# A change to a kernel

A Trainium2 kernel in raw Bass. Each change is traced through the code before it is run; then its result is given, and at the end why.

## The inputs

From the reference program:

~~~python
D_MODEL = 2048
BATCH = 1
SEQ = 256
DEPTH = 1
HEAD_DIM = 128
N_MLSTM_HEADS = D_MODEL // 2 // HEAD_DIM
N_RET_HEADS = D_MODEL // 2 // HEAD_DIM
D_MLSTM = N_MLSTM_HEADS * HEAD_DIM
D_RET = N_RET_HEADS * HEAD_DIM
D_MIX = D_MLSTM + D_RET
D_PROJ = 4 * D_MLSTM + 2 * N_MLSTM_HEADS + 4 * D_RET
CHUNK = 128
CONV_WIDTH = 4
ROPE_BASE = 10000.0
D_FF = -(-(8 * D_MODEL) // (3 * 256)) * 256
NORM_EPS = 1e-6
kernel_name = "hybrid_mlstm_retention_sandwich_block"
SPLITS = list(np.cumsum([D_MLSTM, D_MLSTM, D_MLSTM, D_MLSTM, N_MLSTM_HEADS, N_MLSTM_HEADS, D_RET, D_RET, D_RET]))
_drawn_inputs = setup_inputs
def setup_inputs(seed: int = 0) -> dict:
    key = jax.random.key(seed)
    ks = jax.random.split(key, 20)
    f32 = jnp.float32
    def nrm(k, shape, scale):
        return jax.random.normal(k, shape, f32) * scale
    def gain(k, shape):
        return 1.0 + 0.02 * jax.random.normal(k, shape, f32)
    x = jax.random.normal(ks[0], (BATCH, SEQ, D_MODEL), f32)
    start = jax.random.randint(ks[1], (BATCH, 1), 0, 1024, dtype=jnp.int32)
    positions = (start + jnp.arange(SEQ, dtype=jnp.int32)[None, :]).astype(jnp.int32)
    b_fgate = jnp.linspace(3.0, 6.0, N_MLSTM_HEADS, dtype=f32)[None, :] + nrm(ks[7], (DEPTH, N_MLSTM_HEADS), 0.01)
    return {
        "x": x,
        "positions": positions,
        "g_mix_pre": gain(ks[2], (DEPTH, D_MODEL)),
        "w_in": nrm(ks[3], (DEPTH, D_MODEL, D_PROJ), D_MODEL ** -0.5),
        "conv_w": nrm(ks[4], (DEPTH, CONV_WIDTH, 2 * D_MLSTM), CONV_WIDTH ** -0.5),
        "conv_b": nrm(ks[5], (DEPTH, 2 * D_MLSTM), 0.02),
        "b_igate": nrm(ks[6], (DEPTH, N_MLSTM_HEADS), 0.1),
        "b_fgate": b_fgate,
        "g_mlstm_head": gain(ks[8], (DEPTH, D_MLSTM)),
        "g_ret_head": gain(ks[9], (DEPTH, D_RET)),
        "w_out": nrm(ks[10], (DEPTH, D_MIX, D_MODEL), D_MIX ** -0.5),
        "g_mix_post": gain(ks[11], (DEPTH, D_MODEL)),
        "g_ffn_pre": gain(ks[12], (DEPTH, D_MODEL)),
        "w_gate": nrm(ks[13], (DEPTH, D_MODEL, D_FF), D_MODEL ** -0.5),
        "w_up": nrm(ks[14], (DEPTH, D_MODEL, D_FF), D_MODEL ** -0.5),
        "w_down": nrm(ks[15], (DEPTH, D_FF, D_MODEL), D_FF ** -0.5),
        "g_ffn_post": gain(ks[16], (DEPTH, D_MODEL)),
    }
def setup_inputs(seed=0):
    import zlib
    import numpy as np
    out = dict(_drawn_inputs(seed))
    spreads = {}
    factors = {'conv_b': 2.695,
     'b_igate': 148.377,
     'g_mlstm_head': 57.431,
     'g_ret_head': 48.551,
     'g_mix_post': 3.541,
     'g_ffn_pre': 3.496,
     'g_ffn_post': 53.543}
    for name, (base, spread) in spreads.items():
        noise = np.random.default_rng([zlib.crc32(name.encode()), seed]).standard_normal(out[name].shape)
        drawn = base * np.exp(spread * noise) if base else spread * noise
        out[name] = __import__('jax').numpy.asarray(drawn.astype(out[name].dtype))
    for name, factor in factors.items():
        out[name] = (out[name] * factor).astype(out[name].dtype)
    return out
~~~

## The kernel

This version passes the check below. Parts that the changes do not touch are left out, as marked.

~~~python
import math
from contextlib import ExitStack
import numpy as np
import concourse.bass as bass
from concourse import mybir
ALU = mybir.AluOpType
ACT = mybir.ActivationFunctionType
F32 = mybir.dt.float32
F32R = mybir.dt.float32r
I32 = mybir.dt.int32
P = 128
SEQ = 256
D = 2048
HD = 128
HEADS = 8
DH = HEADS * HD
D_FF = 5632
KT = D // P
KF = D_FF // P
TT = SEQ // P
CONV = 4
EPS = 1e-6
SCALE = HD ** -0.5
COL_RET = 4 * DH + 2 * HEADS
SUB = 1024
RAW_CHUNKS = 4
AHEAD = 4
R_V = 0
R_IN = R_V + 4
R_OUT = R_IN + 12
R_FF = R_OUT + 4
FF_GROUPS = D_FF // 512
FF_FIRST = 8 * (R_FF + 2)
SEVEN = (2, 4, 6)
class Plan:
    def __init__(self, units):
        self.units = units
        self.size = [4 if kind == "S" else 2 for kind in units]
        self.base = [sum(self.size[:n]) for n in range(len(units) + 1)]
        self.subs = self.base[-1]
        self.after_seven = self.base[units.rindex("S") + 1]
# ... lines 42 to 51 stand in the diff
E_OUT = E_IN + 24
E_FF = E_OUT + 4
E_DOWN = E_FF
# ... lines 55 to 59 left out
LOG_GAMMA = [math.log(1.0 - 2.0 ** (-5.0 - h)) for h in range(HEADS)]
S_SQ, S_VAR, S_SD, S_RSTD = 0, 2, 4, 6
S_PSQ, S_PSUM, S_PBIAS, S_PSD, S_PRSTD = 8, 16, 18, 20, 22
# ... lines 63 to 76 stand in the diff
    return R_IN + 3 * group + 2
X_PIECES = (slice(0, 1024), slice(1024, 2048))
SPLIT_TILES = 4
# ... lines 80 to 83 left out
def head_at(rnd, s, first):
    for group in range(4):
        n, odd = divmod(8 * (rnd - gate_round(group)) + s - first, 2)
# ... lines 87 to 92 left out
FREE = (2, 4, 6, 8)
# ... lines 94 to 98 left out
    rnd, s = rnd - (lag > s), (s - lag) % 8
    if R_IN <= rnd < R_OUT:
        order = wide_order(rnd)
        ends = [order.index((u, 3)) for u in range(2)] if order else (3, 7)
# ... lines 103 to 105 left out
def hybrid_layer(nc, x, positions, g_mix_pre, w_in, conv_w, conv_b, b_igate, b_fgate, g_mlstm_head,
                 g_ret_head, w_out, g_mix_post, g_ffn_pre, w_gate, w_up, w_down, g_ffn_post,
                 inv_freq, out):
    with ExitStack() as ctx:
        def sb(name, shape, dt=F32, stack=ctx):
            return stack.enter_context(nc.sbuf_tensor(name, shape, dt))
        def sem(name):
            return ctx.enter_context(nc.semaphore(name))
        raw = sb("raw", [P, RAW_CHUNKS, 2 * SUB])
        w_hi = sb("w_hi", [P, AHEAD, SUB], F32R)
        w_lo = sb("w_lo", [P, AHEAD, SUB], F32R)
        resid = sb("resid", [P, TT, D])
        columns = sb("columns", [P, 2, P])
        ident, coef = columns[:, 0, :], columns[:, 1, :]
        stat = sb("stat", [P, S_HEAD + 2 * S_HEAD_COLS])
# ... lines 121 to 166 left out
        sb("two_tiles", [P, 2, 2 * SEQ], stack=spare)
        part = sb("part", [P, 4, 512], stack=spare)
        spare.close()
# ... lines 170 to 183 stand in the diff
            if j == 2:
                return s_third[:, 1, 0:2, :], s_third[:, 1, 2:4, :]
            return s_lo12(j), s_lo34[:, j]
        def seven_blocks(piece, q):
            blocks = raw[:, q, :].rearrange("p (a c) -> p a c", c=512)
            return (blocks[:, 1:3, :], blocks[:, 3:4, :], blocks[:, 0::2, :], blocks[:, 1::2, :])[piece]
        def slot_blocks(w, slot, piece):
            return w[:, slot, :].rearrange("p (a c) -> p a c", c=512)[:, 0:1 if piece == 1 else 2, :]
# ... lines 192 to 199 left out
        bank = ctx.enter_context(nc.psum_tensor("bank", [P, 8, 512], F32))
        B_S, B_PV, B_T = 4, 5, 7
# ... lines 202 to 204 left out
        def raw_sub(rnd, s):
            order = wide_order(rnd)
            if order:
                u, q = order[s]
                return q, raw[:, q, :].rearrange("p (k c) -> p k c", c=512)[:, :, 256 * u:256 * u + 256]
            return s // 2, raw[:, s // 2, (s % 2) * SUB:(s % 2 + 1) * SUB]
        def part_of(w, rnd, s):
            part = w[:, s % AHEAD, :]
# ... lines 213 to 216 left out
            return bank[:, 4 + h // 2, (h % 2) * SEQ:(h % 2 + 1) * SEQ]
        def pv_out(a):
# ... lines 219 to 224 stand in the diff
        t2_ready = sem("t2_ready")
        t14_ready = sem("t14_ready")
        p1_out = sem("p1_out")
        part_step = sem("part_step")
        part_done = sem("part_done")
        up_sum = sem("up_sum")
        gate_sum = sem("gate_sum")
        raw_full = [sem(f"raw_full{n}") for n in range(RAW_CHUNKS)]
        hi_done = sem("hi_done")
        lo_done = sem("lo_done")
        sub_done = sem("sub_done")
        acc_free = sem("acc_free")
# ... lines 237 to 246 left out
        sq_done = sem("sq_done")
        var_ready = sem("var_ready")
        bias_ready = sem("bias_ready")
        sd_ready = sem("sd_ready")
        resid_ready = sem("resid_ready")
# ... lines 252 to 286 left out
        tile_full = sem("tile_full")
# ... lines 288 to 296 left out
        ff_lo = sem("ff_lo")
# ... lines 298 to 303 left out
        V_POST2 = V_NORM2 + 1
# ... lines 305 to 308 left out
        Q_POST2 = Q_NORM2 + TT
        CHUNKS = 4
        OUT_PARTS = 4
        def pair_of(group, part, u):
            return 4 * group + 2 * part + u
        block = ctx.enter_context(nc.Block())
        @block.sync
        def _(sp):
            def load(rnd, q, src, wait=True, free=FREE, counted=None):
                if wait:
                    sp.wait_ge(lo_done, (8 * rnd if counted is None else counted) - 8 + free[q])
                k = src.shape[1]
                sp.dma_start(raw[:, q, :].rearrange("p (k c) -> p k c", k=k), src)\
                  .then_inc(raw_full[q], 16)
            def rows(w, k0, n, col, width):
                return w[k0 * P:(k0 + n) * P, bass.ds(col, width)].rearrange("(k p) c -> p k c", p=P)
# ... lines 325 to 354 left out
            with sp.Fori(0, 2) as kind:
                with sp.Fori(0, 2) as half:
                    for n, part in enumerate((0, 1, 3)):
                        for q in range(4):
                            col = COL_RET * kind + 512 * half + part * DH
# ... lines 360 to 367 left out
            with sp.Fori(1, 4) as g:
                for q in range(4):
                    load(g + R_OUT, q, rows(w_out, 4 * q, 4, 512 * g, 512))
# ... lines 371 to 381 stand in the diff
            for n in range(4):
                unit_rows(1, n, FF_FIRST - 8 + FREE[n])
            with sp.Fori(1, FF_GROUPS - 1) as i:
                second_half(i)
# ... lines 386 to 395 stand in the diff
                    cols = slice(c * D // OUT_PARTS, (c + 1) * D // OUT_PARTS)
                    sp.dma_start(out[0, t * P:(t + 1) * P, cols], resid[:, t, cols]).then_inc(stored, 16)
            sp.wait_ge(stored, 16 * TT * OUT_PARTS)
        @block.gpsimd
        def _(pool):
# ... lines 401 to 419 left out
            for h in range(HEADS):
                pool.wait_ge(decay_ready, HEADS + h + 1)
                for c in (0, 2):
                    block_ = decay[:, h, c * P:(c + 1) * P]
                    ins = pool.affine_select(block_, block_, [[1, P]], ALU.is_ge, 0.0, base=0,
                                             channel_multiplier=-1)
# ... lines 426 to 447 stand in the diff
                act.activation(stat[:, S_SPARE + 1:S_SPARE + 2], stat[:, S_SPARE:S_SPARE + 1], ACT.Sqrt)
            def hi(rnd, s, first=False):
                if first:
# ... lines 451 to 453 left out
                if not first:
                    act.wait_ge(raw_full[chunk], 16 * (rnd + 1))
# ... lines 456 to 460 left out
            def ahead(rnd, s):
                act.wait_ge(sub_done, 8 * rnd + s + 1)
                hi(rnd, s + AHEAD)
# ... lines 464 to 620 left out
            def squares(pair, g, t, count, dump=B_S):
                act.wait_ge(sq_done, count + TT * g + t)
                act.activation(bank[:, dump, :], acc(pair)[:, t, :], ACT.Square,
                               accum_out=stat[:, S_PSQ + 4 * t + g:S_PSQ + 4 * t + g + 1])\
                   .then_inc(sq_done, 1)
            def post_root(t, count, norm):
                last_root(stat[:, S_PSD + t:S_PSD + t + 1], t, 3, count + TT * 3 + t + 1, TT + norm)
            def last_squares(t, subs, results, count, dump, pair):
                if t == 0:
                    act.wait_ge(tile_full, results)
                else:
                    act.wait_ge(sub_done, subs)
                squares(pair, 3, t, count, dump)
                post_root(t, count, results)
# ... lines 635 to 678 left out
            def gate_silu(i):
                for t in range(TT):
                    act.wait_ge(gate_sum, 2 * i + (t - 1))
                    act.activation(part[:, 2 * t, :], part[:, 2 * t, :], ACT.Silu,
                                   scale=stat[:, S_RSTD + t:S_RSTD + t + 1]).then_inc(silu_done, 1)
            def turned_hi(i, b0):
                act.wait_ge(ffT_full, i + 1)
                for b in range(2):
                    act.activation(ffT[:, bass.ds(4 * i + 2 * b, 2), 0:SEQ],
                                   bank[:, b0 + b, :].rearrange("p (k c) -> p k c", c=SEQ),
                                   ACT.Copy).then_inc(ff_hi, 1)
            for s in range(AHEAD, 8):
                ahead(R_FF, s)
                if s in (4, 5):
                    act.wait_ge(resid_ready, TT * CHUNKS)
                    act.activation(mixed[:, s - 4, :], resid[:, s - 4, :], ACT.Square,
                                   accum_out=stat[:, S_SQ + s - 4:S_SQ + s - 3]).then_inc(sq_done, 1)
                if s == 6:
                    root(stat[:, S_SD:S_SD + 2], stat[:, S_VAR:S_VAR + 2], 2 * HEADS + 1)
            for s in range(AHEAD):
                ahead(R_FF + 1, s)
                if s == 0:
# ... lines 701 to 730 stand in the diff
                    if m == 1 and not first:
                        first_product(i - 1, FULL, c0)
                    unit_hi(i, odd, plan, m)
                    if m == 0 and first:
                        act.wait_ge(s_summed, 3)
                        for j in range(3):
                            act.activation(s_upper(j), s_sum[:, j], ACT.Copy).then_inc(s_rounded, 1)
# ... lines 738 to 741 left out
            ff_group(1, True, first=True)
            with act.Fori(1, FF_GROUPS // 2) as j:
# ... lines 744 to 775 stand in the diff
            def link(ins):
                steps[0] += 1
                ins.then_inc(dve_step, 1)
                dve.wait_ge(dve_step, steps[0])
            def lo(rnd, s):
                rnd, s = rnd + s // 8, s % 8
                dve.wait_ge(hi_done, 8 * rnd + s + 1)
# ... lines 783 to 1044 left out
            def emptied(pair, dst, gain, g, squares0):
                for t in range(TT):
                    dve.wait_ge(sq_done, squares0 + TT * g + t + 1)
                    ins = dve.tensor_tensor(dst[:, t, 512 * g:512 * (g + 1)], acc(pair)[:, t, :],
# ... lines 1049 to 1056 left out
            def last_columns(dst, gain, squares0, t, sd_count, pair):
                dve.wait_ge(sq_done, squares0 + TT * 3 + t + 1)
                link(dve.tensor_tensor(dst[:, t, 3 * 512:D], acc(pair)[:, t, :], gain[:, 3 * 512:D],
                                       ALU.mult))
                dve.wait_ge(sd_ready, sd_count + t)
                link(dve.reciprocal(stat[:, S_PRSTD + t:S_PRSTD + t + 1],
                                    stat[:, S_PSD + t:S_PSD + t + 1]))
            def add_result(src, t, c0, c1):
                dve.scalar_tensor_tensor(resid[:, t, c0:c1], src[:, t, c0:c1],
                                         stat[:, S_PRSTD + t:S_PRSTD + t + 1], resid[:, t, c0:c1],
                                         ALU.mult, ALU.add).then_inc(resid_ready, 1)
# ... lines 1068 to 1113 left out
            def token_norms():
                dve.wait_ge(sq_done, Q_NORM2 + TT)
                dve.tensor_scalar(stat[:, S_VAR:S_VAR + 2], stat[:, S_SQ:S_SQ + 2], 1.0 / D, EPS,
                                  ALU.mult, ALU.add).then_inc(var_ready, 1)
                dve.wait_ge(sd_ready, V_NORM2)
                dve.reciprocal(stat[:, S_RSTD:S_RSTD + 2], stat[:, S_SD:S_SD + 2]).then_inc(norm2_ready, 1)
            def first_gated():
                dve.wait_ge(sub_done, FF_FIRST)
                for t in range(TT):
                    dve.wait_ge(silu_done, t + 1)
# ... lines 1124 to 1139 stand in the diff
                    dve.wait_ge(silu_done, 2 * i + (t + 1))
                    dve.scalar_tensor_tensor(ff(t), ff(t), stat[:, S_RSTD + t:S_RSTD + t + 1],
                                             part[:, 2 * t, :], ALU.mult, ALU.mult).then_inc(ff_ready, 1)
            def turned_lo(i, b0):
                for b in range(2):
                    dve.wait_ge(ff_hi, 2 * i + (b + 1))
                    two_tiles = ffT[:, bass.ds(4 * i + 2 * b, 2), :]
                    dve.tensor_tensor(two_tiles[:, :, SEQ:2 * SEQ],
                                      bank[:, b0 + b, :].rearrange("p (k c) -> p k c", c=SEQ),
                                      two_tiles[:, :, 0:SEQ].bitcast(F32), ALU.subtract).then_inc(ff_lo, 1)
            def seven_sums(j):
# ... lines 1151 to 1159 left out
                dve.tensor_tensor(s_sum[:, j, 3], a12, s_sum[:, j, 1], ALU.subtract).then_inc(s_summed, 1)
            def seven_lo(j):
                dve.wait_ge(s_rounded, j + 1)
                dve.wait_ge(sub_done, FF_FIRST - 8 + SEVEN[j] + 1)
                for dst, n in zip(s_lower(j), (0, 2)):
                    dve.tensor_tensor(dst, s_sum[:, j, n:n + 2], s_upper(j)[:, n:n + 2].bitcast(F32),
# ... lines 1166 to 1188 stand in the diff
                dve.tensor_tensor(u4, p1, p6, ALU.add).then_inc(part_step, 1)
                dve.wait_ge(part_step, 2 * i - 1)
                dve.tensor_tensor(u3, u4, p7, ALU.add).then_inc(part_step, 1)
                dve.wait_ge(part_step, 2 * i)
                dve.tensor_tensor(u4, u4, p5, ALU.add).then_inc(part_done, 1)
                dve.tensor_tensor(x, u3, p5, ALU.add).then_inc(part_done, 1)
            def ff_group(i, odd, plan=FULL, first=False):
                c0, s0 = sum_banks(odd)
# ... lines 1197 to 1222 left out
            ff_group(1, True, first=True)
            with dve.Fori(1, FF_GROUPS // 2) as j:
# ... lines 1225 to 1263 stand in the diff
                return pe.matmul(out_, lhsT, rhs, start=start, stop=stop, skip_group_check=True)
            def transposed(src, t, b, bank_of):
# ... lines 1266 to 1271 left out
            def sub_columns(rnd, s, act_T, pair, quarter):
                pe.wait_ge(lo_done, 8 * rnd + s + 1)
                slot = s % AHEAD
# ... lines 1275 to 1300 left out
            def sub_tokens(count, slot, act_T, pair, k0, last, tiles=range(TT), w_hi=w_hi, w_lo=w_lo):
                pe.wait_ge(lo_done, count)
                for j in range(2):
                    k, w = k0 + j, slice(512 * j, 512 * (j + 1))
                    for t in tiles:
# ... lines 1306 to 1308 left out
                        mm(bank[:, 2 * pair + t, :], hi_x, w_lo[:, slot, w], False, False)
                        ins = mm(bank[:, 2 * pair + t, :], lo_x, w_hi[:, slot, w], False, k == last)
                if TT - 1 in tiles:
                    ins.then_inc(sub_done, 1)
                return ins
            def last_subs(rnd, first, subs, act_T, pair):
                for t in range(TT):
                    for s in range(first, subs):
                        ins = sub_tokens(rnd + s + 1, (rnd + s) % AHEAD, act_T, pair, 2 * s,
                                         2 * subs - 1, (t,))
                    if t == 0:
                        ins.then_inc(tile_full, 1)
            def keep_clock(products, b):
                for _ in range(products):
                    mm(bank[:, b, 0:P], probs[:, 0:P], probs[:, 0:P], True, True)
            def value_products(e, k, t):
                pe.wait_ge(lo_done, 16 * e + k + 1)
                slot = k % AHEAD
# ... lines 1327 to 1519 left out
            for s in range(AHEAD, 8):
                pe.wait_ge(xT_lo, KT + 2 * T0_TILES + 2 * (s - AHEAD) + 2)
                ff_sub(0, 0, s)
            pe.wait_ge(acc_free, E_FF + 2)
            for s in range(8):
                ff_sub(0, 1, s)
            def products(b, act_hi, act_lo, slot, c, first):
                w = slice(512 * c, 512 * (c + 1))
# ... lines 1528 to 1582 stand in the diff
def kernel(**inputs):
    import concourse.bacc as bacc
# ... lines 1585 to 1601 left out
~~~

## The check

Each version is built for the chip and then run in the instruction-level simulator with its race detector on. The run must end, and the outputs must be finite and agree with the reference within bounds. A version can fail by a data race, a semaphore race, a deadlock, NaN or inf, wrong values, a read of memory that it has not written, or a refusal by the build. The simulator fills memory that was never written with NaN and refuses most reads of bytes that still belong to an earlier tile. The race detector takes semaphore waits and drains, with what follows from them, as order. Queue order serves between TensorE's matmuls and transposes, except in the row-tile case below; on another engine it does not order a compute instruction's write after an earlier compute instruction's read, whatever the distance. It also counts as data races, when nothing orders them, two engines on one PSUM bank and 32-partition quadrant, reads included; two matmuls from different row tiles of one tiling mode into one bank and quadrant; and two Pool instructions in which different Q7 cores both read or both write the same 16 partitions, the cores being counted from each operand's start partition. A wait on an engine's compute instruction covers its earlier compute instructions. Most reads of SBUF or PSUM bytes last written under another tensor's name are refused, padding included.

## Change 1, to the kernel above

~~~diff
--- before.py
+++ after.py
@@ -42,10 +42,12 @@
         self.pieces = [(n, piece) for n in range(len(units)) for piece in range(self.size[n])]
 FULL = Plan("RRSRSRSR")
 FINAL = Plan("RRSRSRRR")
+DOWN = Plan("RRSRSRSRSRSRSRSRSRSRRR")
+LAST_HALF = Plan(DOWN.units)
+LAST_HALF.pieces[-4:] = [(20, 0), (21, 0), (20, 1), (21, 1)]
+DOWN_SEVEN = [n for n in range(KF // 2) if DOWN.units[n] == "S"]
 DOWN_FIRST = FF_FIRST + (FF_GROUPS - 2) * FULL.subs + FINAL.subs
-R_DOWN = R_FF + 2 * FF_GROUPS
-DOWN_SUBS = KF // 2
-N_SUBS = DOWN_FIRST + 4 * DOWN_SUBS
+N_SUBS = DOWN_FIRST + 2 * DOWN.subs
 SPLIT_OUT = AHEAD
 T0_TILES = 8
 E_IN = 2
@@ -63,14 +65,28 @@
 S_SPARE = 24
 S_HEAD, S_HEAD_COLS = 32, 16
 H_DEN, H_RECIP, H_SQ, H_VAR, H_SD, H_RSTD, H_SCALE = range(0, 14, 2)
+def down_half(i):
+    return i - FF_GROUPS if isinstance(i, int) and i >= FF_GROUPS else None
 def ff_base(i):
+    if down_half(i) is not None:
+        return DOWN_FIRST + DOWN.subs * down_half(i)
     return FULL.subs * i + (FF_FIRST - FULL.subs)
+def chunk_of(i, n):
+    return (n if down_half(i) is None else KF // 2 * down_half(i) + n) % 4
+def up_arrived(i, n):
+    if down_half(i) is not None:
+        return 16 * (2 * FF_GROUPS - 1 + (KF // 2 * down_half(i) + n) // 4)
+    return 32 * i + 16 * (n // 4 - 1)
+def sums_index(i, n):
+    if down_half(i) is not None:
+        return 3 * FF_GROUPS - 4 + len(DOWN_SEVEN) * down_half(i) + DOWN_SEVEN.index(n)
+    return 3 * i + (SEVEN.index(n) - 3)
 def sum_banks(odd):
     return (4, 0) if odd else (0, 4)
-def ff_slot(odd, m):
+def ff_slot(i, odd, m):
+    if down_half(i) is not None:
+        return (ff_base(i) + m) % AHEAD
     return (m + (0 if odd else FULL.subs)) % AHEAD
-def down_slot(n):
-    return (DOWN_FIRST + n) % AHEAD
 def event_of(rnd, unit):
     return E_IN + 2 * (rnd - R_IN) + unit
 def gate_round(group):
@@ -170,14 +186,20 @@
         ffn = ExitStack()
         ffT = sb("ffT", [P, KF, 2 * SEQ], F32R, stack=ffn)
         last = ExitStack()
-        ff_out = sb("ff_out", [P, TT, D], stack=last)
+        ff_out = sb("ff_out", [P, TT, D // 2], stack=last)
         g_post2 = sb("g_post2", [P, D], stack=last)
+        down_part = sb("down_part", [P, 4, 512], stack=last)
+        d_ops = sb("d_ops", [P, 2, 2, 4, P], F32R, stack=last)
+        d_whole = sb("d_whole", [P, 2, SEQ], stack=last)
+        d_sum = sb("d_sum", [P, 4, P], stack=last)
         last.close()
         h2T = sb("h2T", [P, KT, 2 * SEQ], F32R, stack=ffn)
         s_hi = sb("s_hi", [P, 2, 4, P], F32R, stack=ffn)
         ctx.callback(ffn.close)
-        def ff(t):
-            return part[:, 2 * t + 1, :]
+        def parts(i):
+            return part if down_half(i) is None else down_part
+        def ff(t, i=0):
+            return parts(i)[:, 2 * t + 1, :]
         def s_upper(j):
             return s_hi[:, j] if j < 2 else s_third[:, 0]
         def s_lower(j):
@@ -219,6 +241,9 @@
             return bank[:, B_PV + a % 2, 0:TT * (HD + 1)].rearrange("p (t c) -> p t c", t=TT)
         raw_up = [sem(f"raw_up{n}") for n in range(RAW_CHUNKS)]
         s_summed = sem("s_summed")
+        d_step = sem("d_step")
+        d_rounded = sem("d_rounded")
+        d_ready = sem("d_ready")
         s_rounded = sem("s_rounded")
         s_ready = sem("s_ready")
         t3_ready = sem("t3_ready")
@@ -371,11 +396,13 @@
             for n, w in enumerate((w_gate, w_up)):
                 for q in range(4):
                     load(R_FF + n, q, rows(w, 4 * q, 4, 0, 512))
-            def unit_rows(i, n, freed):
+            def unit_rows(i, n, freed, sources=None):
                 sp.wait_ge(lo_done, freed)
-                for w, half, full in ((w_up, 0, raw_up), (w_gate, 1, raw_full)):
-                    sp.dma_start(raw[:, n % 4, SUB * half:SUB * (half + 1)].rearrange("p (k c) -> p k c", k=2),
-                                 rows(w, 2 * n, 2, 512 * i, 512)).then_inc(full[n % 4], 16)
+                q = chunk_of(i, n)
+                up, gate = sources or ((w_up, 512 * i), (w_gate, 512 * i))
+                for (w, col), half, full in ((up, 0, raw_up), (gate, 1, raw_full)):
+                    sp.dma_start(raw[:, q, SUB * half:SUB * (half + 1)].rearrange("p (k c) -> p k c", k=2),
+                                 rows(w, 2 * n, 2, col, 512)).then_inc(full[q], 16)
             def second_half(i):
                 for n in range(4, 8):
                     unit_rows(i, n, ff_base(i) + FULL.base[n - 3])
@@ -386,10 +413,12 @@
                 for n in range(4):
                     unit_rows(i + 1, n, ff_base(i) + FULL.base[n + 5])
             second_half(FF_GROUPS - 1)
-            for n in range(4 * KF // 4):
-                g, k = divmod(n, KF // 4)
-                load(R_DOWN + n // 4, n % 4, rows(w_down, 4 * k, 4, 512 * g, 512),
-                     counted=DOWN_FIRST + 8 * (n // 4))
+            ends = [ff_base(FF_GROUPS - 1) + FINAL.base[n + 1] for n in range(4, 8)]
+            for half, (up_col, gate_col) in enumerate(((512, 0), (1024, 1536))):
+                i = FF_GROUPS + half
+                ends += [ff_base(i) + DOWN.base[n + 1] for n in range(KF // 2)]
+                for n in range(KF // 2):
+                    unit_rows(i, n, ends[KF // 2 * half + n], ((w_down, up_col), (w_down, gate_col)))
             for t in range(TT):
                 for c in range(OUT_PARTS):
                     sp.wait_ge(resid_ready, TT * CHUNKS + OUT_PARTS * t + c + 1)
@@ -426,22 +455,44 @@
                 ins.then_inc(masked, 1)
             pool.wait_ge(probs_ready, 2 * HEADS)
             pool.dma_start(g_post1[:], g_mix_post[0:1, :].partition_broadcast(P)).then_inc(post_in, 16)
-            def weight_sums(i, j):
-                n = SEVEN[j]
-                b12, b22, b11, b21 = (raw[:, n % 4, 512 * c:512 * (c + 1)] for c in range(4))
-                pool.wait_ge(raw_up[n % 4], 32 * i + 16 * (n // 4 - 1))
+            def weight_sums(i, n, plan, between=None):
+                q, made = chunk_of(i, n), sums_index(i, n)
+                b12, b22, b11, b21 = (raw[:, q, 512 * c:512 * (c + 1)] for c in range(4))
+                pool.wait_ge(raw_up[q], up_arrived(i, n))
                 pool.tensor_tensor(b12, b22, b12, ALU.subtract).then_inc(t3_ready, 1)
-                pool.wait_ge(t2_ready, 3 * i + (j - 2))
+                if between:
+                    between()
+                pool.wait_ge(t2_ready, made + 1)
                 pool.tensor_tensor(b22, b22, b11, ALU.subtract).then_inc(t14_ready, 1)
-                pool.wait_ge(lo_done, ff_base(i) + (FULL.base[n] + 2))
+                pool.wait_ge(lo_done, ff_base(i) + (plan.base[n] + 2))
                 pool.tensor_tensor(b21, b21, b11, ALU.subtract).then_inc(t14_ready, 1)
             with pool.Fori(1, FF_GROUPS - 1) as i:
-                for j in range(3):
-                    weight_sums(i, j)
-            for j in range(2):
-                weight_sums(FF_GROUPS - 1, j)
+                for n in SEVEN:
+                    weight_sums(i, n, FULL)
+            for n in SEVEN[:2]:
+                weight_sums(FF_GROUPS - 1, n, FINAL)
             pool.wait_ge(sub_done, DOWN_FIRST)
             pool.dma_start(g_post2[:], g_ffn_post[0:1, :].partition_broadcast(P)).then_inc(post_in, 16)
+            def token_sums(d, n):
+                a11, a21 = d_whole[:, 0, 0:P], d_whole[:, 0, P:SEQ]
+                a12, a22 = d_whole[:, 1, 0:P], d_whole[:, 1, P:SEQ]
+                if d:
+                    pool.wait_ge(d_step, 5 * d)
+                    pool.wait_ge(d_ready, d)
+                pool.tensor_tensor(d_whole[:], ffT[:, 2 * n:2 * n + 2, 0:SEQ].bitcast(F32),
+                                   ffT[:, 2 * n:2 * n + 2, SEQ:2 * SEQ].bitcast(F32), ALU.add).then_inc(d_step, 1)
+                pool.wait_ge(d_step, 5 * d + 1)
+                pool.tensor_tensor(d_sum[:, 0], a21, a22, ALU.add).then_inc(d_step, 1)
+                pool.tensor_tensor(d_sum[:, 2], a11, a21, ALU.subtract).then_inc(d_step, 1)
+                pool.wait_ge(d_step, 5 * d + 2)
+                pool.tensor_tensor(d_sum[:, 1], d_sum[:, 0], a11, ALU.subtract).then_inc(d_step, 1)
+                pool.wait_ge(d_step, 5 * d + 4)
+                pool.tensor_tensor(d_sum[:, 3], a12, d_sum[:, 1], ALU.subtract).then_inc(d_step, 1)
+            pool.wait_ge(ff_lo, 2 * FF_GROUPS - 2)
+            for half in range(2):
+                for c, n in enumerate(DOWN_SEVEN):
+                    d = len(DOWN_SEVEN) * half + c
+                    weight_sums(FF_GROUPS + half, n, DOWN, between=lambda: token_sums(d, n))
         @block.scalar
         def _(act):
             def square_root_table():
@@ -701,30 +752,29 @@
                     first_silu()
             def unit_hi(i, odd, plan, m):
                 n, piece = plan.pieces[m]
-                q, arrived = n % 4, 16 * (n // 4)
+                q, slot, arrived = chunk_of(i, n), ff_slot(i, odd, m), up_arrived(i, n)
                 act.wait_ge(sub_done, ff_base(i) + (m - 3))
                 if plan.units[n] == "R":
                     if piece == 0:
-                        act.wait_ge(raw_up[q], 32 * i + (arrived - 16))
+                        act.wait_ge(raw_up[q], arrived)
                     else:
-                        act.wait_ge(raw_full[q], 32 * i + (arrived + 16 * (R_FF + 1)))
-                    act.activation(w_hi[:, ff_slot(odd, m), :], raw[:, q, SUB * piece:SUB * (piece + 1)],
+                        act.wait_ge(raw_full[q], arrived + 16 * (R_FF + 2))
+                    act.activation(w_hi[:, slot, :], raw[:, q, SUB * piece:SUB * (piece + 1)],
                                    ACT.Copy).then_inc(hi_done, 1)
                     return
-                j = SEVEN.index(n)
                 if piece == 0:
-                    act.wait_ge(raw_up[q], 32 * i + (arrived - 16))
-                    act.wait_ge(raw_full[q], 32 * i + (arrived + 16 * (R_FF + 1)))
+                    act.wait_ge(raw_up[q], arrived)
+                    act.wait_ge(raw_full[q], arrived + 16 * (R_FF + 2))
                 elif piece == 2:
-                    act.wait_ge(t3_ready, 3 * i + (j - 2))
-                    act.wait_ge(t2_ready, 3 * i + (j - 2))
+                    act.wait_ge(t3_ready, sums_index(i, n) + 1)
+                    act.wait_ge(t2_ready, sums_index(i, n) + 1)
                 elif piece == 3:
-                    act.wait_ge(t14_ready, 6 * i + (2 * j - 4))
-                act.activation(slot_blocks(w_hi, ff_slot(odd, m), piece), seven_blocks(piece, q),
+                    act.wait_ge(t14_ready, 2 * sums_index(i, n) + 2)
+                act.activation(slot_blocks(w_hi, slot, piece), seven_blocks(piece, q),
                                ACT.Copy).then_inc(hi_done, 1)
             def first_product(i, plan, s0):
                 act.wait_ge(sub_done, ff_base(i) + plan.after_seven)
-                act.activation(part[:, 0, :], bank[:, s0 + 2, :], ACT.Copy).then_inc(p1_out, 1)
+                act.activation(parts(i)[:, 0, :], bank[:, s0 + 2, :], ACT.Copy).then_inc(p1_out, 1)
             def ff_group(i, odd, plan=FULL, first=False):
                 c0, s0 = sum_banks(odd)
                 for m in range(plan.subs):
@@ -744,32 +794,43 @@
                 ff_group(2 * j, False)
                 ff_group(2 * j + 1, True)
             ff_group(FF_GROUPS - 1, False, FINAL)
-            def ahead(r, s):
-                act.wait_ge(sub_done, 8 * r + (DOWN_FIRST + s + 1))
-                r, s = r + (s + AHEAD) // 8, (s + AHEAD) % 8
-                act.wait_ge(raw_full[s // 2], 16 * r + 16 * (R_DOWN + 1))
-                act.activation(w_hi[:, down_slot(s), :], raw_sub("down", s)[1], ACT.Copy).then_inc(hi_done, 1)
-            for s in range(-AHEAD, 8):
-                if s == -3:
-                    first_product(FF_GROUPS - 1, FINAL, 4)
-                ahead(0, s)
-                if s == -1:
-                    gate_silu(FF_GROUPS - 1)
-                if s == 1:
-                    turned_hi(FF_GROUPS - 1, 0)
-                    square_root_table()
-            for g in range(4):
-                full, end = divmod(DOWN_SUBS * (g + 1) - 1, 8)
-                with act.Fori(max(3 * g, 1), full) as r:
-                    for s in range(8):
-                        ahead(r, s)
-                for s in range(8 if g < 3 else 8 - AHEAD):
-                    ahead(full, s)
-                    if s == end:
-                        for t in range(TT):
-                            squares(2 + g % 2, g, t, Q_POST2, 0)
-            for t in range(TT):
-                last_squares(t, N_SUBS, 2, Q_POST2, 0, 3)
+            def square_dump(i):
+                return bank[:, 4 if i == FF_GROUPS + 1 else 7, :]
+            def sum_squares(i, block_, g):
+                for t in range(TT):
+                    act.wait_ge(up_sum if block_ else gate_sum, 2 * i + (t - 1))
+                    if Q_POST2 + TT * g + t > Q_POST2:
+                        act.wait_ge(sq_done, Q_POST2 + TT * g + t)
+                    act.activation(square_dump(i),
+                                   down_part[:, 2 * t + block_, :], ACT.Square,
+                                   accum_out=stat[:, S_PSQ + 4 * t + g:S_PSQ + 4 * t + g + 1])\
+                       .then_inc(sq_done, 1)
+                    if g == 3:
+                        post_root(t, Q_POST2, 2)
+            def down_group(half, plan):
+                i, odd = FF_GROUPS + half, half == 0
+                c0, s0 = sum_banks(odd)
+                for m in range(plan.subs):
+                    if m == 1:
+                        first_product(i - 1, DOWN if half else FINAL, c0)
+                    unit_hi(i, odd, plan, m)
+                    n, piece = plan.pieces[m]
+                    if plan.units[n] == "S" and piece == 1:
+                        d = len(DOWN_SEVEN) * half + DOWN_SEVEN.index(n)
+                        act.wait_ge(d_step, 5 * d + 5)
+                        act.activation(d_ops[:, d % 2, 0], d_sum[:], ACT.Copy).then_inc(d_rounded, 1)
+                    if m == 3 and half == 0:
+                        gate_silu(i - 1)
+                    if m == 5 and half == 0:
+                        turned_hi(i - 1, s0)
+                        square_root_table()
+                    if m in (5, 7) and half == 1:
+                        sum_squares(i - 1, m // 7, m // 7)
+            down_group(0, DOWN)
+            down_group(1, LAST_HALF)
+            first_product(FF_GROUPS + 1, DOWN, 4)
+            sum_squares(FF_GROUPS + 1, 1, 2)
+            sum_squares(FF_GROUPS + 1, 0, 3)
         @block.vector
         def _(dve):
             steps = [0]
@@ -1124,16 +1185,18 @@
                     dve.scalar_tensor_tensor(ff(t), acc(1)[:, t, :],
                                              stat[:, S_RSTD + t:S_RSTD + t + 1], ff(t),
                                              ALU.mult, ALU.mult).then_inc(ff_ready, 1)
-            def up_sums(i, plan, c0):
+            def up_sums(i, plan, c0, subs=None):
                 dve.wait_ge(part_done, 2 * i)
-                dve.wait_ge(sub_done, ff_base(i) + (plan.subs - 1))
+                dve.wait_ge(sub_done, ff_base(i) + (subs or plan.subs - 1))
                 for t in range(TT):
-                    dve.tensor_tensor(ff(t), ff(t), bank[:, c0 + 2 + t, :], ALU.add).then_inc(up_sum, 1)
+                    dve.tensor_tensor(ff(t, i), ff(t, i), bank[:, c0 + 2 + t, :], ALU.add).then_inc(up_sum, 1)
+            def gate_sum_of(i, t, c0):
+                gate = parts(i)[:, 2 * t, :]
+                dve.tensor_tensor(gate, gate, bank[:, c0 + t, :], ALU.add).then_inc(gate_sum, 1)
             def gate_sums(i, plan, c0):
                 dve.wait_ge(sub_done, ff_base(i) + plan.subs)
                 for t in range(TT):
-                    dve.tensor_tensor(part[:, 2 * t, :], part[:, 2 * t, :], bank[:, c0 + t, :],
-                                      ALU.add).then_inc(gate_sum, 1)
+                    gate_sum_of(i, t, c0)
             def gated(i):
                 dve.wait_ge(up_sum, 2 * i)
                 for t in range(TT):
@@ -1166,23 +1229,22 @@
                                       ALU.subtract).then_inc(s_ready, 1)
             def unit_lo(i, odd, plan, m):
                 n, piece = plan.pieces[m]
-                q, slot = n % 4, ff_slot(odd, m)
+                q, slot = chunk_of(i, n), ff_slot(i, odd, m)
                 dve.wait_ge(hi_done, ff_base(i) + (m + 1))
                 if plan.units[n] == "R":
                     dve.tensor_tensor(w_lo[:, slot, :], raw[:, q, SUB * piece:SUB * (piece + 1)],
                                       w_hi[:, slot, :].bitcast(F32), ALU.subtract).then_inc(lo_done, 1)
                     return
-                j = SEVEN.index(n)
                 dve.tensor_tensor(slot_blocks(w_lo, slot, piece), seven_blocks(piece, q),
                                   slot_blocks(w_hi, slot, piece).bitcast(F32), ALU.subtract)\
                    .then_inc(lo_done, 1)
                 if piece == 0:
                     dve.wait_ge(lo_done, ff_base(i) + (m + 1))
-                    dve.wait_ge(t3_ready, 3 * i + (j - 2))
+                    dve.wait_ge(t3_ready, sums_index(i, n) + 1)
                     dve.tensor_tensor(raw[:, q, 1024:1536], raw[:, q, 0:512], raw[:, q, 1024:1536], ALU.add)\
                        .then_inc(t2_ready, 1)
             def partial_sums(i, plan, s0):
-                p1, u4, u3, x = (part[:, c, :] for c in range(4))
+                p1, u4, u3, x = (parts(i)[:, c, :] for c in range(4))
                 p7, p5, p6 = bank[:, s0, :], bank[:, s0 + 1, :], bank[:, s0 + 3, :]
                 dve.wait_ge(sub_done, ff_base(i) + plan.after_seven)
                 dve.wait_ge(p1_out, i)
@@ -1225,39 +1287,66 @@
                 ff_group(2 * j, False)
                 ff_group(2 * j + 1, True)
             ff_group(FF_GROUPS - 1, False, FINAL)
-            def down_lo(r, s):
-                r, s = r + s // 8, s % 8
-                dve.wait_ge(hi_done, 8 * r + (DOWN_FIRST + s + 1))
-                dve.tensor_tensor(w_lo[:, down_slot(s), :], raw_sub("down", s)[1],
-                                  w_hi[:, down_slot(s), :].bitcast(F32), ALU.subtract).then_inc(lo_done, 1)
-            for s in range(-AHEAD, 8):
-                if s == -3:
-                    partial_sums(FF_GROUPS - 1, FINAL, 4)
-                if s == -2:
-                    up_sums(FF_GROUPS - 1, FINAL, 0)
-                if s == -1:
-                    gate_sums(FF_GROUPS - 1, FINAL, 0)
-                if s == 0:
-                    gated(FF_GROUPS - 1)
-                down_lo(0, s + AHEAD)
-                if s == 1:
-                    turned_lo(FF_GROUPS - 1, 0)
-            for g in range(4):
-                full, end = divmod(DOWN_SUBS * (g + 1) - 1, 8)
-                with dve.Fori(max(3 * g, 1), full) as r:
-                    for s in range(8):
-                        down_lo(r, s + AHEAD)
-                for s in range(8 if g < 3 else 8 - AHEAD):
-                    down_lo(full, s + AHEAD)
-                    if s == end:
-                        if g == 0:
+            def gained(i, block_, g, waited=True):
+                for t in range(TT):
+                    dve.wait_ge(sq_done, Q_POST2 + TT * g + t + 1)
+                    block = down_part[:, 2 * t + block_, :]
+                    dst = block if i > FF_GROUPS else ff_out[:, t, 512 * g:512 * (g + 1)]
+                    ins = dve.tensor_tensor(dst, block, g_post2[:, 512 * g:512 * (g + 1)], ALU.mult)
+                ins.then_inc(acc_free, 1)
+                if g == 2:
+                    squares_so_far = stat[:, S_PSQ:S_PSQ + 4 * TT].rearrange("p (t g) -> p t g", t=TT)
+                    link(dve.tensor_reduce(stat[:, S_PSUM:S_PSUM + TT], squares_so_far[:, :, 0:3],
+                                           mybir.AxisListType.X, ALU.add))
+                    dve.tensor_scalar(stat[:, S_PBIAS:S_PBIAS + TT], stat[:, S_PSUM:S_PSUM + TT],
+                                      1.0 / D, EPS, ALU.mult, ALU.add).then_inc(bias_ready, 1)
+            def down_group(half, plan):
+                i, odd = FF_GROUPS + half, half == 0
+                c0, s0 = sum_banks(odd)
+                for m in range(plan.subs):
+                    if m == 1:
+                        partial_sums(i - 1, DOWN if half else FINAL, c0)
+                    if m == 2:
+                        up_sums(i - 1, DOWN if half else FINAL, s0)
+                    if m == 3:
+                        gate_sums(i - 1, DOWN if half else FINAL, s0)
+                    if m == 4 and half == 0:
+                        gated(i - 1)
+                    unit_lo(i, odd, plan, m)
+                    n, piece = plan.pieces[m]
+                    if plan.units[n] == "S" and piece == 1:
+                        d = len(DOWN_SEVEN) * half + DOWN_SEVEN.index(n)
+                        dve.wait_ge(d_rounded, d + 1)
+                        dve.tensor_tensor(d_ops[:, d % 2, 1], d_sum[:], d_ops[:, d % 2, 0].bitcast(F32),
+                                          ALU.subtract).then_inc(d_ready, 1)
+                    if m == 5 and half == 0:
+                        turned_lo(i - 1, s0)
+                    if m in (6, 8) and half == 1:
+                        if m == 6:
                             dve.wait_ge(post_in, 32)
-                        emptied(2 + g % 2, ff_out, g_post2, g, Q_POST2)
+                        gained(i - 1, m // 8, m // 8)
+            down_group(0, DOWN)
+            down_group(1, LAST_HALF)
+            partial_sums(FF_GROUPS + 1, DOWN, 4)
+            up_sums(FF_GROUPS + 1, LAST_HALF, 0, DOWN.subs - 2)
+            gained(FF_GROUPS + 1, 1, 2)
             dve.wait_ge(acc_free, E_DOWN + 4 + 1)
             for t in range(TT):
-                last_columns(ff_out, g_post2, Q_POST2, t, V_POST2, 3)
-                for c in range(OUT_PARTS):
-                    add_result(ff_out, t, c * D // OUT_PARTS, (c + 1) * D // OUT_PARTS)
+                if t == 0:
+                    dve.wait_ge(tile_full, 2)
+                else:
+                    dve.wait_ge(sub_done, N_SUBS)
+                gate_sum_of(FF_GROUPS + 1, t, 0)
+            for t in range(TT):
+                dve.wait_ge(sq_done, Q_POST2 + TT * 3 + t + 1)
+                link(dve.tensor_tensor(down_part[:, 2 * t, :], down_part[:, 2 * t, :], g_post2[:, 1536:D], ALU.mult))
+                dve.wait_ge(sd_ready, V_POST2 + t)
+                link(dve.reciprocal(stat[:, S_PRSTD + t:S_PRSTD + t + 1], stat[:, S_PSD + t:S_PSD + t + 1]))
+                for c, result in enumerate((ff_out[:, t, 0:512], ff_out[:, t, 512:1024],
+                                            down_part[:, 2 * t + 1, :], down_part[:, 2 * t, :])):
+                    cols = slice(512 * c, 512 * (c + 1))
+                    dve.scalar_tensor_tensor(resid[:, t, cols], result, stat[:, S_PRSTD + t:S_PRSTD + t + 1],
+                                             resid[:, t, cols], ALU.mult, ALU.add).then_inc(resid_ready, 1)
         @block.tensor
         def _(pe):
             def mm(out_, lhsT, rhs, start, stop):
@@ -1528,55 +1617,74 @@
                 mm(bank[:, b, :], act_hi, w_hi[:, slot, w], first, False)
                 mm(bank[:, b, :], act_hi, w_lo[:, slot, w], False, False)
                 return mm(bank[:, b, :], act_lo, w_hi[:, slot, w], False, False)
-            def seven_products(i, odd, plan, n, c0, s0):
-                j, k, first = SEVEN.index(n), 2 * n, n == SEVEN[0]
+            def seven_piece(i, odd, plan, m, c0, s0):
+                n, piece = plan.pieces[m]
+                k, slot = 2 * n, ff_slot(i, odd, m)
+                half = down_half(i)
+                first = n == (SEVEN if half is None else DOWN_SEVEN)[0]
+                turned_act = h2T if half is None else ffT
                 def tokens(t, c):
-                    return (h2T[:, k + c, t * P:(t + 1) * P], h2T[:, k + c, SEQ + t * P:SEQ + (t + 1) * P])
-                lo12, lo34 = s_lower(j)
-                s1, s2, s3, s4 = ((s_upper(j)[:, c, :], (lo12, lo34)[c // 2][:, c % 2, :]) for c in range(4))
-                for piece, pair in enumerate((((c0 + 2, s4, False), (s0 + 2, tokens(0, 0), first)),
-                                              ((c0, tokens(0, 1), False),),
-                                              ((s0, s3, first), (s0 + 3, s2, first)),
-                                              ((s0 + 1, s1, first), (c0 + 1, tokens(1, 1), False)))):
-                    m = plan.base[n] + piece
-                    pe.wait_ge(lo_done, ff_base(i) + (m + 1))
-                    if first and piece == 2:
-                        pe.wait_ge(ff_lo, 2 * i)
-                    for c, (b, operand, new_) in enumerate(pair):
-                        ins = products(b, *operand, ff_slot(odd, m), c, new_)
-                    ins.then_inc(sub_done, 1)
+                    return (turned_act[:, k + c, t * P:(t + 1) * P],
+                            turned_act[:, k + c, SEQ + t * P:SEQ + (t + 1) * P])
+                if half is None:
+                    j = SEVEN.index(n)
+                    s1, s2, s3, s4 = ((s_upper(j)[:, c, :], s_lower(j)[c // 2][:, c % 2, :]) for c in range(4))
+                else:
+                    d = len(DOWN_SEVEN) * half + DOWN_SEVEN.index(n)
+                    s1, s2, s3, s4 = ((d_ops[:, d % 2, 0, c, :], d_ops[:, d % 2, 1, c, :]) for c in range(4))
+                    if piece == 0:
+                        pe.wait_ge(d_ready, d + 1)
+                pe.wait_ge(lo_done, ff_base(i) + (m + 1))
+                if first and piece == 2:
+                    pe.wait_ge(ff_lo, 2 * i if half != 1 else 2 * FF_GROUPS)
+                pair = (((c0 + 2, s4, False), (s0 + 2, tokens(0, 0), first)), ((c0, tokens(0, 1), False),),
+                        ((s0, s3, first), (s0 + 3, s2, first)),
+                        ((s0 + 1, s1, first), (c0 + 1, tokens(1, 1), False)))[piece]
+                for c, (b, operand, new_) in enumerate(pair):
+                    ins = products(b, *operand, slot, c, new_)
+                ins.then_inc(sub_done, 1)
             def ff_group(i, odd, plan=FULL, first=False):
                 c0, s0 = sum_banks(odd)
                 if not first:
                     pe.wait_ge(part_done, 2 * i - 2)
-                for n, kind in enumerate(plan.units):
-                    if kind == "R":
-                        for piece in range(2):
-                            m = plan.base[n] + piece
-                            sub_tokens(ff_base(i) + (m + 1), ff_slot(odd, m), h2T, c0 // 2 + 1 - piece, 2 * n,
-                                       KT - 1)
-                            if m == 1:
-                                turned_ff(i - 1, s0)
+                for m, (n, piece) in enumerate(plan.pieces):
+                    if plan.units[n] == "R":
+                        sub_tokens(ff_base(i) + (m + 1), ff_slot(i, odd, m), h2T, c0 // 2 + 1 - piece, 2 * n, KT - 1)
+                        if m == 2:
+                            turned_ff(i - 1, s0)
                     else:
-                        if n == SEVEN[0]:
+                        if n == SEVEN[0] and piece == 0:
                             pe.wait_ge(*((s_ready, 6) if first else (ff_ready, 2 * i)))
-                        seven_products(i, odd, plan, n, c0, s0)
+                        seven_piece(i, odd, plan, m, c0, s0)
             ff_group(1, True, first=True)
             with pe.Fori(1, FF_GROUPS // 2) as j:
                 ff_group(2 * j, False)
                 ff_group(2 * j + 1, True)
             ff_group(FF_GROUPS - 1, False, FINAL)
-            pe.wait_ge(part_done, 2 * FF_GROUPS - 2)
-            for g in range(4):
-                pe.wait_ge(acc_free, E_DOWN + g + 1)
-                for s in range(DOWN_SUBS if g < 3 else DOWN_SUBS - AHEAD):
-                    n = DOWN_SUBS * g + s
-                    if g == 0:
-                        pe.wait_ge(ff_lo, s + 1)
-                    sub_tokens(DOWN_FIRST + n + 1, down_slot(n), ffT, 2 + g % 2, 2 * s, KF - 1)
-                    if g == 0 and s == 1:
-                        turned_ff(FF_GROUPS - 1, 0)
-            last_subs(DOWN_FIRST + 3 * DOWN_SUBS, DOWN_SUBS - AHEAD, DOWN_SUBS, ffT, 3)
+            def down_group(half, plan):
+                i, odd = FF_GROUPS + half, half == 0
+                c0, s0 = sum_banks(odd)
+                pe.wait_ge(part_done, 2 * i - 2)
+                for m in range(plan.subs - 2 * half):
+                    n, piece = plan.pieces[m]
+                    if plan.units[n] == "R":
+                        if n == KF // 2 - 4:
+                            pe.wait_ge(ff_lo, 2 * FF_GROUPS)
+                        sub_tokens(ff_base(i) + (m + 1), ff_slot(i, odd, m), ffT, c0 // 2 + 1 - piece, 2 * n, KF - 1)
+                        if m == 2 and half == 0:
+                            turned_ff(i - 1, s0)
+                    else:
+                        if n == DOWN_SEVEN[0] and piece == 0:
+                            pe.wait_ge(gate_sum, 2 * i - 2)
+                        seven_piece(i, odd, plan, m, c0, s0)
+            down_group(0, DOWN)
+            down_group(1, LAST_HALF)
+            for t in range(TT):
+                for m in (DOWN.subs - 2, DOWN.subs - 1):
+                    i, n = FF_GROUPS + 1, LAST_HALF.pieces[m][0]
+                    ins = sub_tokens(ff_base(i) + (m + 1), ff_slot(i, False, m), ffT, 0, 2 * n, KF - 1, (t,))
+                if t == 0:
+                    ins.then_inc(tile_full, 1)
 _INS = ["x", "positions", "g_mix_pre", "w_in", "conv_w", "conv_b", "b_igate", "b_fgate",
         "g_mlstm_head", "g_ret_head", "w_out", "g_mix_post", "g_ffn_pre", "w_gate", "w_up", "w_down",
         "g_ffn_post"]
~~~

### Trace

1. Hunks in order.
 - Constants: `DOWN`, `LAST_HALF`, `DOWN_SEVEN`, new `N_SUBS`.
 - Helpers: `down_half`, `chunk_of`, `up_arrived`, `sums_index`, `ff_slot`.
 - SBUF: `ff_out` halved; `down_part`, `d_ops`, `d_whole`, `d_sum` laid under `h2T`/`s_hi`.
 - Semaphores `d_step`, `d_rounded`, `d_ready`.
 - SP: w_down arrives as up/gate halves.
 - Pool: `weight_sums` generalised, `token_sums` added.
 - ACT: `unit_hi`, `sum_squares` with dumps in bank 7 or 4, `down_group`.
 - DVE: sums into `down_part`, `gained`, `down_group`, new tail.
 - PE: `seven_piece`, `down_group`, split last subs.

2. Numbers. FULL has 22 subs and FINAL 20. DOWN is 22 units with S at 2, 4, ..., 18, so 9·4 + 13·2 = 62 subs. R_FF = 20, FF_FIRST = 176, DOWN_FIRST = 176 + 198 + 20 = 394, N_SUBS = 518. `ff_base(11)` = 394 and `ff_base(12)` = 456. Group 10 begins at 374 and 374 % 4 = 2, which matches (m+22)%4; the down slots start at 394 % 4 = 2 and 456 % 4 = 0, so slots run on without a jump.

3. Do the loads stay in step? Group 10 leaves `raw_up` at 16·20 = 320 per chunk; the first down load needs 16·21 = 336. `raw_full` adds 16·22, matching 22 earlier rounds. Half 1 starts on chunk 22 % 4 = 2, continuing the rotation. `ends` starts at 388, 390, 392, 394, then the ends of each down unit; load 4 waits for unit 0, the earlier user of chunk 0. The final load uses `ends[43]`, the end of half 1's unit 17, ahead of the reordered pieces. The freeing `lo_done` follows the unit's last ACT read and the Pool writes that ACT waited for. Closed.

4. SBUF overlay. `last` totals 8+8+8+8+2+2 = 36 KiB, and `h2T` + `s_hi` is 32+4 = 36 KiB. The first new writer is Pool, after `pool.wait_ge(sub_done, DOWN_FIRST)`, which is past all `h2T` and `s_hi` products. `d_ops` is written after `d_step`, so it follows that wait too. `down_part` is first written in half 1. Every new tensor is written under its own name before it is read.

5. Pool sums, d = 0: increments 1 (whole), 2 (S1), 3 (S3), 4 (S2), 5 (S4). S2 waits for 2 and S4 for 4. For d = 1, `d_step` ≥ 5 and `d_ready` ≥ 1 protect `d_whole` and `d_sum`. Pool needs `ff_lo` ≥ 20, so k tiles 0..39 exist; the largest S unit is 18, k = 36, 37. `sums_index` runs 27, 28 in group 10 and then 29, so `t2_ready` and `t3_ready` continue. The lambda is called inside its own iteration, so its `d` and `n` are current. All operands are SBUF.

6. Does PE read group 10's ffT tiles (k = 40..43) in time? `if n == KF // 2 - 4` tests 18, which is an S unit, so that wait in the R branch never runs. However, half 0's first S unit at piece 2 waits `pe.wait_ge(ff_lo, 2 * i ...)` with i = 11, which is 22. That is reached at m = 6, well before unit 20, so the dead test is harmless. DVE supplies the count at m = 5 (`turned_lo`), before `unit_lo(6)`, so no cycle forms.

7. PSUM handover in half 0: c0 = 4, s0 = 0. PE waits `part_done` ≥ 20 before writing banks 4..7. Banks 0..3 hold group 10's totals; the first S unit waits `gate_sum` ≥ 20, and DVE's `up_sums` precedes that. In half 1, c0 = 0 and s0 = 4; PE waits `part_done` 22, then `gate_sum` ≥ 22 before m = 4 writes bank 6. The result reads are ordered.

8. The new ACT dumps: `return bank[:, 4 if i == FF_GROUPS + 1 else 7, :]`. In half 1, `if m in (5, 7) and half == 1: sum_squares(i - 1, m // 7, m // 7)` passes i-1 = 11, so both calls write bank 7, all 128 partitions. Does PE use bank 7 in that stretch? Unit 2 has base 4, so its pieces are m = 4, 5, 6, 7. Piece 0 writes banks 2 and 6, piece 1 bank 0, piece 2 `((s0, s3, first), (s0 + 3, s2, first))` banks 4 and 7, and piece 3 banks 5 and 1. PE therefore starts accumulating in bank 7 at m = 6.

9. First call, m = 5. ACT issues its two Squares after `unit_hi(5)` and before `unit_hi(6)`. PE at m = 6 waits `lo_done` 456+7, DVE waited for `hi_done` 463, and that increment comes after the Squares. These dumps are ordered before PE's first bank 7 write.

10. Second call, m = 7, issued after `unit_hi(7)`. Could something place it before or after PE's m = 6?
 - For before: PE's m = 6 needs `lo_done` 463, hence only hi up to m = 6. Its `ff_lo` 22 was met in half 0. No wait makes it follow ACT's m = 7.
 - For after: `unit_hi(7)` waits `sub_done` ≥ 456+4, which covers m = 0..3 only, and `t14_ready`, whose Pool producer waits `lo_done` 456+6. Neither reaches sub 6. `sum_squares` waits `up_sum` 21+t, supplied by DVE at m = 2, and the `sq_done` chain of g = 0, also old.

 Thus ACT's Square into bank 7 and PE's products into bank 7 have no order.

11. The same accumulator is then extended at m = 12 (unit 4, piece 2) and read as p6 by `partial_sums(12)`. A Square landing after m = 6 would overwrite the partial sum, so values are at risk too. The Trainium skill's PSUM page says that two engines on one bank and quadrant collide as a hardware error even for disjoint columns; here the columns coincide.

12. Remaining places. `gained` raises `acc_free` three times, as many as the removed `emptied` calls (its g = 3 never fired, since end = 7 lies outside range(4)), so `E_DOWN + 5` is still reached. The final dump to bank 4 follows `up_sum` 23 and `part_done` 24, after p7 was read, with PE then on banks 0 and 1. `up_sums(..., DOWN.subs - 2)` fits pieces 58, 59 being the up halves of units 20 and 21. Column blocks 0, 512, 1024, 1536 agree with g = 0..3. `down_part` reuse in half 1's tail follows `sub_done`, which covers DVE's earlier reads through `lo_done`.

13. Weighing: counts, loads, overlay and Pool sums hold. The standing fault is the second `sum_squares` of half 1, which writes bank 7 while PE's m = 6 may be writing it. No schedule gives an ordering edge, so a detector following semaphores should report it in every run. Wrong values could follow but would come later. The forecast is a PSUM data race between ACT and PE.

Verdict before the run: it fails with a data race (chance of passing: 5 in 100).

### Result

The version failed with a data race.

~~~text
PsumBankConflict: PSUM bank conflict (core 0): Activation WRITE(bank) and the earlier PE WRITE(bank) both use PSUM bank 7, partitions 0-31, and nothing orders them: the earlier instruction is PE instruction #5217 and engine Activation is only synchronized with PE instructions through #5202.
Prior Instruction I-9067 :  PE Matmult out=[dt.float32@bank_set+3584:[[4096, 128], [1, 512]]] in=[dt.float32r@w_hi_set+2560:[[4096, 128], [1, 512]], dt.float32r@d_ops_set+1664:[[2048, 128], [1, 128]]] start_tensor_calc=False stop_tensor_calc=False tile_size=(128, 128) tile_position=(0, 0)  update:S[sub_done]++1
Current Instruction I-2658 : ACT Activation wait:S[sq_done]>=48 out=[dt.float32@bank_set+3584:[[4096, 128], [1, 512]], dt.float32@stat_set+9:[[64, 128], [1, 1]]] in=[dt.float32@down_part_set+512:[[2048, 128], [1, 512]], 0, 1, 0] func=ActivationFunctionType.Square  update:S[sq_done]++1
~~~

## Trying a fix

Step 10 found it. The Activation write, with `stat` offset 9 and `down_part` offset 512, is the g = 1, t = 0 Square issued at m = 7; PE #5217 is a bank 7 product of m = 6. Both Square pairs must precede `unit_hi(6)`, as step 9's pair does.

~~~diff
--- before.py
+++ after.py
@@ -825,6 +825,7 @@
                         turned_hi(i - 1, s0)
                         square_root_table()
-                    if m in (5, 7) and half == 1:
-                        sum_squares(i - 1, m // 7, m // 7)
+                    if m == 5 and half == 1:
+                        for g in range(2):
+                            sum_squares(i - 1, g, g)
             down_group(0, DOWN)
             down_group(1, LAST_HALF)
~~~

All four Squares now precede `unit_hi(6)`, whose `hi_done` leads through `lo_done` to PE's first bank 7 write at m = 6. Their inputs come from DVE at m = 2 and 3, so no cycle forms, and the `sq_done` counts stay the same. The remaining risk is the tail, which the failed run never reached: its bank 4 dumps, the split last subs and the numerical bounds. Counts there agree, so a pass is likely. Chance of passing: 84 in 100.

The patched version passed the check.

The run confirms the cure, the tail and the bounds in the simulator; the patched version was not run on a chip. ACT's `unit_hi(6)` now also comes behind the second Square pair, which waits for `up_sum`. "must precede `unit_hi(6)`" is too strong: it holds only while the dump stays in PSUM and no other wait puts the Squares before PE's m = 6. Dumping into SBUF that no engine is using would have served too.

## Why change 1 failed

The deciding rule is the check's: accesses of two engines to one PSUM bank and quadrant must be ordered by semaphore waits or drains, or by what follows from them. The Trainium skill's PSUM page calls such an overlap a hardware error, so a chip would raise that error whenever the accesses overlap in time (not run). Before the change, `squares` dumped into bank 0 while the down products accumulated in banks 4 to 7; the new groups use all eight banks.

The trace in hindsight. The trace's forecast was right. Step 10 decided it: "covers m = 0..3 only" is exactly the message's limit, and step 8 names the right bank and products. Recounted, these hold: 62 subs, 394, 456 and 518, the 36 KiB overlay, `ends`, `sums_index` 27 to 29, and m = 12 for unit 4. The first call at m = 5, ordered by step 9, was not the one reported, and the patched version rests on that same ordering for both calls. Step 11's overwritten sum was not run. The patched version keeps the dead `KF // 2 - 4` test and the bank 4 dump at the end, which agrees with steps 6 and 12. Step 12's final `acc_free` total leans on left-out lines.

To carry over. When a throwaway output is parked in a PSUM bank, list the other engines' reads and writes of that bank and quadrant on both sides of it, and check that a chain of waits orders the dump against each, here against the sub that first writes the bank; lookahead waits such as `m - 3` stop several subs short.
